# A change to a kernel

A Trainium2 kernel in raw Bass. Each change is traced through the code before it is run; then its result is given, and at the end why.

## The inputs

From the reference program:

~~~python
D_MODEL = 1024
BATCH = 1
SEQ = 256
DEPTH = 1
DEC_BATCH = 8
DEC_SEQ = 4
PAST_LEN = 2048
PAGE_SIZE = 128
ML_H = 4
ML_DK = 128
ML_DV = 128
ML_W = ML_H * ML_DV
MLSTM_CHUNK = 64
GD_H = 4
GD_DK = 128
GD_DV = 128
GD_W = GD_H * GD_DV
GD_CONV_CH = 2 * GD_H * GD_DK + GD_W
CONV_W = 4
GDN_CHUNK = 64
XA_H = 4
XA_DH = 128
XA_W = XA_H * XA_DH
MEM_LEN = 256
N_GROUPS = 4
EXPERTS_PER_GROUP = 4
N_EXPERTS = N_GROUPS * EXPERTS_PER_GROUP
TOP_K_IN_GROUP = 2
D_EXPERT = 512
EPS = 1e-6
IN_SIZES = (ML_H * ML_DK, ML_H * ML_DK, ML_W, ML_H, ML_H, ML_W,
            GD_CONV_CH, GD_H, GD_H, GD_W,
            XA_W,
            D_MODEL, D_MODEL, D_MODEL)
N_IN = sum(IN_SIZES)
kernel_name = 'hybrid_mlstm_gdn_memxattn_hmoe_step'
~~~

The reference program's inputs, by name, type and shape:

~~~text
x_prompt: float32 [1, 256, 1024]
x_sample: float32 [8, 4, 1024]
mem_prompt: float32 [1, 256, 1024]
cache_mem_k: float32 [1, 8, 256, 4, 128]
cache_mem_v: float32 [1, 8, 256, 4, 128]
state_mlstm_C: float32 [1, 8, 4, 128, 128]
state_mlstm_n: float32 [1, 8, 4, 128]
state_mlstm_m: float32 [1, 8, 4]
state_gdn_S: float32 [1, 8, 4, 128, 128]
state_gdn_conv: float32 [1, 8, 3, 1536]
norm_mix: float32 [1, 1024]
w_in: float32 [1, 1024, 7696]
b_igate: float32 [1, 4]
b_fgate: float32 [1, 4]
mlstm_norm: float32 [1, 512]
conv_w: float32 [1, 4, 1536]
a_log: float32 [1, 4]
dt_bias: float32 [1, 4]
gdn_norm: float32 [1, 128]
mem_norm: float32 [1, 1024]
w_mem_kv: float32 [1, 1024, 1024]
w_br_mlstm: float32 [1, 512, 1024]
w_br_gdn: float32 [1, 512, 1024]
w_br_xattn: float32 [1, 512, 1024]
w_out: float32 [1, 1024, 1024]
norm_ffn: float32 [1, 1024]
w_router_group: float32 [1, 1024, 4]
b_router_group: float32 [1, 4]
w_router_expert: float32 [1, 1024, 16]
b_router_expert: float32 [1, 16]
w_exp_gate: float32 [1, 16, 1024, 512]
w_exp_up: float32 [1, 16, 1024, 512]
w_exp_down: float32 [1, 16, 512, 1024]
final_norm: float32 [1024]
~~~

## The kernel

This version passes the check below. Parts that the changes do not touch are left out, as marked.

~~~python
from contextlib import ExitStack
import numpy as np
import concourse.bass as bass
from concourse import mybir
F32 = mybir.dt.float32
I32 = mybir.dt.int32
ALU = mybir.AluOpType
ACT = mybir.ActivationFunctionType
AX = mybir.AxisListType
D = 1024
KD = D // 128
SEQ, NB, DS = 256, 8, 4
NS = NB * DS
T = SEQ + NS
TILES = [(0, 128), (128, 128), (SEQ, NS)]
H, DH = 4, 128
W = H * DH
DA = DH + 1
L = 128
NP = SEQ // L
NCH = NP + NB
SUB = 64
CW = 4
CCH = 3 * W
NCT = CCH // 128
HIST = CW - 1
MEM = 256
G, EG = 4, 4
E = G * EG
SLOTS = 64
EPS = 1e-6
NEG = -1e30
RING, UNIT = 6, 4096
RING0 = 4
ATTN_SLOT = 3
NSCRAP = 40
ARENA, SMALL = 19056, 1515
QSCALE = DH ** -0.5
PASSES = -(-T // SLOTS)
LEVELS = 6
O_Q, O_K, O_V = 0, W, 2 * W
O_IF = 3 * W
O_MO = O_IF + 2 * H
O_GQKV = O_MO + W
O_GAB = O_GQKV + CCH
O_GOUT = O_GAB + 2 * H
O_XQ = O_GOUT + W
O_GATE = O_XQ + W
C_ID, C_NEGP, C_NEGS, C_LVL = 0, 128, 256, 288
C_SEL = C_LVL + LEVELS * 128
C_BROW = C_SEL + H * 128
C_BCOL = C_BROW + NB * NS
C_IOTA = C_BCOL + NB
C_TRI = C_IOTA + SLOTS
C_FIRST = C_TRI + 128
C_TID = C_FIRST + 3 * EG
# ... lines 57 to 63 stand in the diff
    t = np.zeros((128, C_ALL), np.float32)
    s, l = np.arange(128)[:, None], np.arange(128)[None, :]
    t[:, C_ID:C_ID + 128] = s == l
    t[:, C_NEGP:C_NEGP + 128] = np.where((s // L == l // L) & (s <= l), 0, NEG)
    t[:NS, C_NEGS:C_NEGS + NS] = np.where((s // DS == l // DS) & (s <= l), 0, NEG)[:NS, :NS]
    for k in range(LEVELS):
        n = 1 << k
        t[:, C_LVL + 128 * k:C_LVL + 128 * (k + 1)] = (s // n + 1 == l // n) & (l // n % 2 == 1)
    for h in range(H):
        t[h, C_SEL + 128 * h:C_SEL + 128 * (h + 1)] = 1
    for b in range(NB):
        t[:, C_BROW + NS * b:C_BROW + NS * (b + 1)] = np.arange(NS) // DS == b
        t[:, C_BCOL + b] = np.arange(128) % NS // DS == b
    t[:, C_IOTA:C_IOTA + SLOTS] = np.arange(SLOTS)
    t[:, C_TRI:C_TRI + 128] = s < l
# ... lines 79 to 84 stand in the diff
    return ap.to_broadcast(list(shape))
def build(nc, a, out):
    ctx = ExitStack()
    def sb(name, *shape):
        return ctx.enter_context(nc.sbuf_tensor(name, list(shape), F32))
    def sem(name):
        return ctx.enter_context(nc.semaphore(name))
    ring = sb("ring", 128, RING, UNIT)
    cst = sb("cst", 128, C_N)
    ones = sb("ones", 128, 128)
    hT = sb("hT", 128, KD, T)
    brT = [sb(f"brT{j}", 128, H, T) for j in range(3)]
    small = sb("small", 128, SMALL)
    arena = sb("arena", 128, ARENA)
    flag = ctx.enter_context(nc.sbuf_tensor("flag", [1, 1], I32))
    PS = ctx.enter_context(nc.psum_tensor("PS", [128, 8, 512], F32))
    ident = cst[:, C_ID:C_ID + 128]
    at = [0]
    def tiny(*shape):
        n = int(np.prod(shape[1:]))
        v = small[0:shape[0], at[0]:at[0] + n]
        at[0] += n
        assert at[0] <= SMALL
        if len(shape) == 3:
            v = v.rearrange("p (a b) -> p a b", b=shape[2])
        if len(shape) == 4:
            v = v.rearrange("p (a b c) -> p a b c", b=shape[2], c=shape[3])
        return v
    def place(start, *shape):
        n = int(np.prod(shape[1:]))
        assert start + n <= ARENA, (start, shape)
        v = arena[0:shape[0], start:start + n]
        if len(shape) == 3:
            v = v.rearrange("p (a b) -> p a b", b=shape[2])
        if len(shape) == 4:
            v = v.rearrange("p (a b c) -> p a b c", b=shape[2], c=shape[3])
        return v, start + n
    NV = 3 * KD + H + 1 + NB * H
    vecT = tiny(128, NV)
    tailT = tiny(128, NCT, HIST * (NB + 1))
    V_MIX, V_ML, V_GD, V_FFN = 0, KD, KD + H, KD + H + 1
    V_N0 = V_FFN + KD
    V_MEM = V_N0 + NB * H
    cwT = tiny(128, NCT, NB * HIST + CW)
    ss = tiny(128, 5)
    rstd = tiny(128, 5)
    gffn = tiny(128, KD)
    bias4 = tiny(H, 5)
    brb = tiny(128, 20)
# ... lines 134 to 142 left out
    COL_RS, COL_W, COL_IW, COL_EN, COL_G, COL_B, COL_EG, COL_KD = range(8)
    full = [sem(f"full{b}") for b in range(8)]
    free = [sem(f"free{b}") for b in range(8)]
    ring_full = [sem(f"ring_full{s}") for s in range(RING + 2)]
    uses, count = {}, [0] * 8
    def filled(name):
        b, n = uses[name]
        return full[b], n + 1
    def bank_of(name):
        return PS[:, uses[name][0], :]
    def freed(name):
        return free[uses[name][0]]
    dve_step, act_step = sem("dve_step"), sem("act_step")
    steps = {"dve": 0, "act": 0}
    def dstep(ins):
        steps["dve"] += 1
        ins.then_inc(dve_step, 1)
        nc.vector.wait_ge(dve_step, steps["dve"])
    def astep(ins):
        steps["act"] += 1
        ins.then_inc(act_step, 1)
        nc.scalar.wait_ge(act_step, steps["act"])
    S = {}
    def sg(name):
        if name not in S:
            S[name] = sem(name)
        return S[name]
    def taken(name):
        b, n = uses[name]
        return free[b], n + 1
    def lv(t, k):
        return LEVELS * t + k
    def spare(start, *shape):
        n = int(np.prod(shape[1:]))
        assert start + n <= (RING - RING0) * UNIT
        v = ring[0:shape[0], RING0:RING, :].rearrange("p a b -> p (a b)")[:, start:start + n]
        if len(shape) == 3:
            v = v.rearrange("p (a b) -> p a b", b=shape[2])
        if len(shape) == 4:
            v = v.rearrange("p (a b c) -> p a b c", b=shape[2], c=shape[3])
        return v, start + n
    KT, p = place(0, 128, H, MEM)
    memv, p = place(p, 128, 2, W)
    A0 = p
    xin, p = place(5828, 128, 5, D)
    memT, p = place(p, 128, KD, MEM)
    junk, p = place(p, 128, D)
    wg, p = place(p, 128, KD, 16)
    vrow, p = place(p, NV - KD, 128)
# ... lines 192 to 197 stand in the diff
    q_t, p = place(p, 128, 3, W)
    k_t, p = place(p, 128, 3, W)
    v_a, p = place(p, 128, 3, H * DA)
    mo, p = place(p, 128, 3, W)
    gout, p = place(p, 128, 3, W)
    M0 = p
    qTt, p = place(p, 128, W)
    kTt, p = place(p, 128, W)
    qwTt, p = place(p, 128, W)
    dT, p = place(p, 128, W)
    sT, p = place(p, 128, W)
    num, p = place(p, 128, W)
    Cp, p = place(p, 128, H, DA)
    k_stack, q = place(p, 128, DH)
    v_stack, _ = place(q, 128, DA)
    vblk, _ = place(M0, 128, NB, DA)
    sform, p = place(p + NB * DA + NB * NS, 128, 5, H * NS)
    rowG, _ = place(M0 + 5120, H, T)
    nrow, _ = place(M0 + 5408, NB * H + H, 128)
    gtmp, _ = place(M0 + 4608, 128, W)
    rset, _ = place(p - 640, H, T)
    early = [place(x, 128, 2, W)[0] for x in (B0, B0 + 3 * W, B0 + 6 * W, B0 + 6 * W + 3 * H * DA)]
    cvT, p = spare(0, 128, NCT, T)
    stmp, _ = spare(p, 128, 2, 4 * T)
    kT, p = spare(p, 128, W)
    qT, p = spare(p, 128, W)
    qdT, p = spare(p, 128, W)
    kbT, p = spare(p, 128, W)
    QKT, p = spare(p, 128, W)
    S0_ = p
    Cs, _ = spare((RING - RING0) * UNIT - H * NB * DA, 128, H, NB, DA)
    qwm, _ = place(M0 + NB * DA, 128, H, NB, NS)
    mixed, p = place(B0, 128, KD, T)
    sig, _ = place(p, 128, 2, T)
    B1 = p + 2 * W
    late_sig, p = place(B1 + H * NB * NS, 128, 6, T)
    assert p <= M0 - 3 * W
    mixT, _ = place(M0, 128, KD, T)
    def attn(start, *shape):
        n = int(np.prod(shape[1:]))
        assert start + n <= UNIT
        v = ring[0:shape[0], ATTN_SLOT, start:start + n]
        return (v.rearrange("p (a b) -> p a b", b=shape[2]) if len(shape) == 3 else v), start + n
    KTb, Vb = [None, None], [None] * 4
    KTb[0], p = attn(0, 128, H, MEM)
    KTb[1], p = attn(p, 128, H, MEM)
    spT, _ = attn(0, 128, 2, NB * 4 * NS)
    hcs, _ = attn(p, 128, 128)
    qm, p = attn(p, 128, H, NB * NS)
# ... lines 247 to 278 left out
    x2, p = place(ARENA - 3 * D, 128, 3, D)
# ... lines 280 to 283 left out
    xrows = nc.dram_tensor("moe_in", (2 * T, D), F32, kind="Internal").ap()
    zrows = nc.dram_tensor("moe_out", (2 * T, D), F32, kind="Internal").ap()
    slot_token = nc.dram_tensor("moe_token", (E * SLOTS, 1), mybir.dt.uint32, kind="Internal").ap()
    hT_flat = hT[:, :, :].rearrange("p a b -> p (a b)")
    PAIR_STEP = B1
    h2p, p = place(B0, 128, 3, D)
    assert p <= PAIR_STEP
    x2T = hT[:, :, :]
    hg, p = place(M0, 128, KD, 4 * SLOTS)
    assert PAIR_STEP + UNIT <= M0 and p <= ARENA - 3 * D
    xg0, p = place(UNIT, 128, D)
    assert p <= B0
    xg = [xg0, hT_flat[:, 0:D]]
    turned_w = [place(UNIT + D + T * j, 128, T)[0] for j in range(2)]
    assert UNIT + D + 2 * T <= B0
    tails = [brT[0][0:HIST * (NB + 1)].rearrange("p a b -> p (a b)")[:, 512 * g:512 * g + 512] for g in range(2)]
    tails.append(place(UNIT + D, HIST * (NB + 1), 512)[0])
    last_w = [hT_flat[:, 2 * D:2 * D + EG * SLOTS], place(B0 + 3 * D, 128, EG * SLOTS)[0],
              place(PAIR_STEP + UNIT, NS, EG * SLOTS)[0]]
    assert B0 + 3 * D + EG * SLOTS <= PAIR_STEP and PAIR_STEP + UNIT + EG * SLOTS <= M0
    yrows = ring[:, 2:4, :].rearrange("p a b -> p (a b)")[:, 0:3 * D].rearrange("p (t n) -> p t n", t=3)
    scaled = [xg[0][:, 0:512], xg[0][:, 512:1024], xg[1][:, 0:512]]
    gfin = cst[:, C_LVL + 512:C_LVL + 512 + D]
    assert C_LVL + 512 + D <= C_BCOL
    outp = [hT_flat[:, D:2 * D], brT[2][:, :, :].rearrange("p a b -> p (a b)")[:, 0:D]]
# ... lines 309 to 362 left out
    for kind, j, n in (("br", 0, 0), ("gate", 0, 0), ("gate", 0, 1), ("gate", 2, 0), ("br", 2, 0), ("gate", 2, 1),
# ... lines 364 to 367 left out
        else:
            units.append((("gate", j, n), cols_of(w_in, O_GATE + j * D + n * 512)))
# ... lines 370 to 382 left out
    GROUP = [("xT", j, (5, 6, 7, 5)[j]) for j in range(4)] + [("gu", e, e % 2) for e in range(4)]
# ... lines 384 to 422 left out
        before = UNIT_SLOT.count(s_)
# ... lines 424 to 491 left out
    def _(pe):
        def use(name, b):
            uses[name] = (b, count[b])
            if count[b]:
                pe.wait_ge(free[b], count[b])
            count[b] += 1
            return PS[:, b, :]
        def turn_rows(j, banks):
            n = NS if j == 2 else 128
            for hf, b in enumerate(banks):
                o = use(("xT", j, hf), b)
# ... lines 503 to 507 left out
        def run_ones(n):
            for _ in range(n):
                pe.matmul(PS[:, 5, 0:128], ones[:, :], ones[:, :], start=True, stop=True)
        pe.wait_ge(sg("ones"), 1)
        run_ones(9)
        pe.wait_ge(sg("id_in"), 16)
        pe.wait_ge(sg("xin3"), 16)
        turn_rows(3, (0, 1))
        pe.wait_ge(sg("mem_norm_in"), 16)
        o = use("memvec", 7)
        pe.transpose(o[:, 0:KD], memrow, ident[0:KD, 0:KD]).then_inc(full[7], 1)
        run_ones(2)
        pe.wait_ge(sg("xin4"), 16)
        turn_rows(4, (2, 3))
        pe.wait_ge(sg("vrow_in"), 16 * 5)
        o = use("vec", 6)
        pe.transpose(o[:, 0:NV - KD], vrow, ident[0:NV - KD, 0:NV - KD]).then_inc(full[6], 1)
        def samples(o, src, chunks, w, done):
            for k in range(chunks):
                for c in range(4):
                    ins = pe.matmul(o[NS * c:NS * c + NS, 0:128], src[:, k, SEQ:T], w(k)[:, 128 * c:128 * c + 128],
                                    start=(k == 0), stop=(k == chunks - 1))
            ins.then_inc(done, 1)
        def project(name, src, tiles, banks):
            pe.wait_ge(*unit_ready(name))
            for t, b in zip(tiles, banks):
                t0, n = TILES[t]
                o = use((name, t), b)
                if t == 2:
                    samples(o, src, KD, lambda k: unit(name)[:, 512 * k:512 * k + 512], full[b])
                    continue
                for k in range(KD):
                    ins = pe.matmul(o[0:n, :], src[:, k, t0:t0 + n], unit(name)[:, 512 * k:512 * k + 512],
                                    start=(k == 0), stop=(k == KD - 1))
                ins.then_inc(full[b], 1)
            unit_last[name] = (name, tiles[-1])
        oo = [use(("kvK", t), t) for t in range(2)]
        for half in range(2):
            for t in range(2):
                pe.wait_ge(*taken(("xT", 3 + t, half)))
                for k in range(4 * half, 4 * half + 4):
                    if t == 0 and k % 2 == 0:
                        pe.wait_ge(*(unit_ready("kvK") if k == 6 else (sg(f"kvK{k // 2}"), 16)))
                    ins = pe.matmul(oo[t], memT[:, k, 128 * t:128 * t + 128], unit("kvK")[:, 512 * k:512 * k + 512],
                                    start=(k == 0), stop=(k == KD - 1))
                if half:
                    ins.then_inc(full[t], 1)
        unit_last["kvK"] = ("kvK", 1)
        for j, banks in ((0, (4, 5)), (1, (7, 6)), (2, (4, 5))):
# ... lines 557 to 562 stand in the diff
            for h in range(2):
                for m in range(2):
                    ins = pe.transpose(o[:, 256 * h + 128 * m:256 * h + 128 * m + 128],
                                       memk[:, m, 128 * (2 * hf + h):128 * (2 * hf + h) + 128], ident)
            ins.then_inc(full[4 + hf], 1)
        pe.wait_ge(sg("crow_in"), 32)
        o = use("crow", 7)
        nr = NB * HIST + CW
# ... lines 571 to 584 stand in the diff
        pe.wait_ge(sg("rows"), 1)
        for j, (name, b) in enumerate((("cols", 7), ("dec", 6))):
            o = use(name, b)
            for t, (t0, n) in enumerate(TILES):
                ins = pe.transpose(o[0:n, 128 * t:128 * t + 128], STK[j][:, t0:t0 + n], ident)
            if j == 0:
                ins.then_inc(full[b], 1)
        pe.wait_ge(sg("ones"), 1)
        pe.wait_ge(sg("blk"), 1)
        pe.matmul(PS[:, 6, 384:384 + 2 * H * NCH], ones[64:64 + H, :], blk.rearrange("p j h c -> p (j h c)"),
                  start=True, stop=True).then_inc(full[6], 1)
        def in_chunks(t):
            n, m = TILES[t][1], min(L, TILES[t][1])
            return [(h, slice(c, c + m), slice(h * n + c, h * n + c + m)) for h in range(H) for c in range(0, n, m)]
        def in_blocks(t):
            n, m = TILES[t][1], min(SUB, TILES[t][1])
            return [(h, slice(c, c + m), slice(h * n + c, h * n + c + m)) for h in range(H) for c in range(0, n, m)]
        def spread_rows(name, b, row, t):
            t0, n = TILES[t]
            m = min(L, n)
            o = use(name, b)
            for h, r, hc in in_chunks(t):
                ins = pe.matmul(o[r, hc], cst[0:H, C_SEL + 128 * h:C_SEL + 128 * h + m],
                                row[:, t0 + r.start:t0 + r.stop], start=True, stop=True)
            ins.then_inc(full[b], 1)
        def turn(name, b, src, n):
            o = use(name, b)
            for h in range(H):
                ins = pe.transpose(o[:, h * n:(h + 1) * n], src[:, 128 * h:128 * h + 128], ident[0:n, 0:n])
            ins.then_inc(full[b], 1)
        def fill(k, halves=(0, 1)):
            b = 6 + k % 2
            u, c = f"g{k // 4}", k % 4
            if c == 0 and 0 in halves:
                pe.wait_ge(*unit_ready(u))
            if 0 in halves:
                use(("cv", k), b)
            o = bank_of(("cv", k))
            for kk in range(4 * halves[0], 4 * halves[-1] + 4):
                ins = pe.matmul(o[:, 0:T], unit(u)[:, 512 * kk + 128 * c:512 * kk + 128 * c + 128],
                                hT[:, kk, :], start=(kk == 0), stop=(kk == KD - 1))
            if 1 in halves:
                ins.then_inc(full[b], 1)
                unit_last[u] = ("cv", k)
        def fill_at(t, point):
            for k in FILL[t][point]:
                fill(k)
        def first_forms(t):
            n = TILES[t][1]
# ... lines 634 to 638 left out
        def query(h):
# ... lines 640 to 643 left out
            for kk in range(KD):
                ins = pe.matmul(o[:, 0:T], unit("xq")[:, 512 * kk + 128 * h:512 * kk + 128 * h + 128],
                                hT[:, kk, :], start=(kk == 0), stop=(kk == KD - 1))
# ... lines 647 to 702 left out
        for t, (t0, n) in enumerate(TILES):
# ... lines 704 to 722 left out
            for h, r, hc in in_chunks(t) if t < 2 else ():
                ins = pe.matmul(oo[h // 2][r, (h % 2) * DA:(h % 2 + 1) * DA], sx[r, hc],
                                v_a[r, t, h * DA:(h + 1) * DA], start=(h % 2 == 0), stop=(t == 0 and h % 2 == 1),
                                skip_group_check=True)
# ... lines 727 to 731 left out
            if t < 2:
                if t:
                    pe.wait_ge(*taken(("Cu", t - 1, 0)))
                    pe.wait_ge(*taken(("Cu", t - 1, 1)))
                    for h in range(H):
                        ins = pe.matmul(oo[h // 2][0:n, (h % 2) * DA:(h % 2 + 1) * DA], qwx[:, h * n:(h + 1) * n],
                                        Cp[:, h, :], start=False, stop=(h % 2 == 1), skip_group_check=True)
# ... lines 739 to 741 left out
                for h in range(H):
                    ins = pe.matmul(uu[h // 2][:, (h % 2) * DA:(h % 2 + 1) * DA],
                                    k_t[0:n, t, 128 * h:128 * h + 128], v_a[0:n, t, h * DA:(h + 1) * DA],
                                    start=(h % 2 == 0), stop=(h % 2 == 1), skip_group_check=True)
# ... lines 746 to 749 left out
            else:
                o = use(("num", t, 0), 4)
                pe.wait_ge(sg("qwm"), 1)
                for h in range(H):
                    pe.matmul(o[NS * h:NS * h + NS, 0:DA], sx[0:n, h * n:(h + 1) * n],
                              v_a[0:n, t, h * DA:(h + 1) * DA], start=True, stop=False, skip_group_check=True)
                for b in range(NB):
                    for h in range(H):
                        ins = pe.matmul(o[NS * h:NS * h + NS, 0:DA], qwm[:, h, b, :], Cs[:, h, b, :], start=False,
                                        stop=(b == NB - 1), skip_group_check=True)
# ... lines 760 to 781 left out
            else:
# ... lines 783 to 788 left out
                project("gout", hT, (0,), (7,))
# ... lines 790 to 808 left out
        project("gout", hT, (1,), (7,))
        turn_probabilities(1)
        project("gout", hT, (2,), (1,))
# ... lines 812 to 835 left out
        def gate_quarter(j, c, quarter):
# ... lines 837 to 843 left out
            for k in range(2 * quarter, 2 * quarter + 2):
                ins = pe.matmul(PS[:, b, 0:T], w[:, 512 * k + 128 * (c % 4):512 * k + 128 * (c % 4) + 128], hT[:, k, :],
# ... lines 846 to 849 left out
        def branch(j, c, b=7):
# ... lines 851 to 853 left out
            for k in range(H):
                ins = pe.matmul(o[:, 0:T], unit(("br", j))[:, D * k + 128 * c:D * k + 128 * c + 128], brT[j][:, k, :],
# ... lines 856 to 896 left out
        for t, (t0, n) in enumerate(TILES):
# ... lines 898 to 978 left out
            if t < 2:
# ... lines 980 to 982 left out
                for h in range(H):
                    ins = pe.matmul(o[:, hv[h]], Um[:, hc[h]], raw[:, 2, hv[h]], start=(h == 0),
                                    stop=(t == 0 and h == H - 1), skip_group_check=True)
                if t:
                    pe.wait_ge(*taken(("wT", t)))
                    pe.wait_ge(*taken(("So", t - 1)))
                    for h in range(H):
                        ins = pe.matmul(o[:, hv[h]], kbT[:, hc[h]], Sp[:, hv[h]], start=False, stop=(h == H - 1),
                                        skip_group_check=True)
                ins.then_inc(full[4], 1)
                part_at(t, "vn")
                if t:
                    pe.wait_ge(*taken(("qdT", t)))
                    o = use(("go", t), 1)
                    for h in range(H):
                        pe.matmul(o[:, hv[h]], qdT[:, hc[h]], Sp[:, hv[h]], start=(h == 0), stop=False,
                                  skip_group_check=True)
# ... lines 1000 to 1005 left out
                for h in range(H):
                    ins = pe.matmul(o[:, hv[h]], QKT[:, hc[h]], vn[:, hv[h]], start=(t == 0 and h == 0),
                                    stop=(h == H - 1), skip_group_check=True)
# ... lines 1009 to 1011 left out
            else:
# ... lines 1013 to 1018 left out
                for b in range(NB):
                    for h in range(H):
                        pe.matmul(o[hp[h], 0:DH], qdm[:, h, b, :], Ss[h][:, b, :], start=(b == 0), stop=False,
                                  skip_group_check=True)
                o2 = use("vn2", 4)
                for h in range(H):
                    pe.matmul(o2[hp[h], 0:DH], Um[0:n, hc[h]], raw[0:n, 2, hv[h]], start=True, stop=False,
                              skip_group_check=True)
                pe.wait_ge(sg("nwm"), 1)
                for b in range(NB):
                    for h in range(H):
                        ins = pe.matmul(o2[hp[h], 0:DH], nwm[:, h, b, :], Ss[h][:, b, :], start=False,
                                        stop=(b == NB - 1), skip_group_check=True)
# ... lines 1032 to 1034 left out
                for h in range(H):
                    ins = pe.matmul(o[hp[h], 0:DH], QKT[0:n, hc[h]], vns[:, hv[h]], start=False, stop=True,
                                    skip_group_check=True)
# ... lines 1038 to 1040 left out
        for which in rest_of(parts_done):
# ... lines 1042 to 1071 left out
        def logit_part(t, k):
            t0, n = TILES[t]
            g, m = k % 4, 32 if k < KD - 1 else 20
            return pe.matmul(bank_of(("lgT", t))[32 * g:32 * g + m, 0:n], wr_flat[:, 20 * k:20 * k + m],
                             x2T[:, k, t0:t0 + n], start=(k < 4), stop=(k >= 4), skip_group_check=True)
# ... lines 1077 to 1112 left out
        def rank_part(t, u):
            n, m = TILES[t][1], TILES[u][1]
            return pe.matmul(bank_of("late_rank" if t == 1 else "rank")[0:n, E * t:E * t + E], cst[0:n, C_TRI:C_TRI + n] if u == t else ones[0:m, 0:n],
                             msk[0:m, u, :], start=(u == 0), stop=(u == t), skip_group_check=True)
        def pick_part(t, k):
            hf, c = divmod(k, 4)
            return pe.matmul(gbank("xT", hf)[:, 128 * c:128 * c + 128],
                             h2p[:, t, 512 * hf + 128 * c:512 * hf + 128 * c + 128], pick[:, t, :],
                             start=(t == 0 and c == 0), stop=(t == 1), skip_group_check=True)
        def early_picks(chunks):
            for k in chunks:
                if k % 4 == 0:
                    pe.wait_ge(*gtaken("xT", k // 4, 0, 0))
                for t in (0, 2):
                    pick_part(t, k)
        def last_picks():
            for k in range(KD):
                ins = pick_part(1, k)
                if k % 4 == 3:
                    ins.then_inc(gfull("xT", k // 4), 1)
# ... lines 1133 to 1201 left out
        def turn_slots(pr_, p, g):
# ... lines 1203 to 1205 left out
            for hf in range(2):
                pe.wait_ge(*gtaken("xT", 2 * pr_ + hf, p, g))
                o = gbank("xT", 2 * pr_ + hf)
# ... lines 1209 to 1211 left out
                ins.then_inc(gfull("xT", 2 * pr_ + hf), 1)
# ... lines 1213 to 1302 left out
        def gate_up(e, p, g):
# ... lines 1304 to 1310 left out
            for k in range(KD):
                if e % 2 == 0 and k % 4 == 0:
                    pe.wait_ge(*moved("xT", e + k // 4, p, g))
# ... lines 1314 to 1328 left out
        def last_down(p):
# ... lines 1330 to 1333 left out
            for hf in range(2):
# ... lines 1335 to 1337 left out
                for nn in range(2):
                    for cc in range(2):
                        c = 2 * hf + cc
                        for x in range(2):
                            w = gunit("d", 2 + x, g)[:, D * c + 512 * nn:D * c + 512 * nn + 512]
                            ins = pe.matmul(gbank("dn", 2 + nn)[64 * x:64 * x + 64, :],
                                            actT[2 + x][:, 128 * cc + 64 * hf:128 * cc + 64 * hf + 64], w,
                                            start=(c == 0), stop=(c == 3), skip_group_check=True)
                    if hf:
                        ins.then_inc(gfull("dn", 2 + nn), 1)
        def down(pr_, p, g):
            for e in (2 * pr_, 2 * pr_ + 1):
                pe.wait_ge(*moved("aT", e, p, g))
            if (g, pr_) == (G - 1, 1):
                last_down(p)
                return
            for nn in range(2):
                for x in range(2):
                    pe.wait_ge(*gready("d", 2 * pr_ + x, p, g))
                pe.wait_ge(*gtaken("dn", 2 * pr_ + nn, p, g))
                o = gbank("dn", 2 * pr_ + nn)
                for c in range(4):
                    hf, cc = c // 2, c % 2
                    for x in range(2):
                        w = gunit("d", 2 * pr_ + x, g)[:, D * c + 512 * nn:D * c + 512 * nn + 512]
                        ins = pe.matmul(o[64 * x:64 * x + 64, :],
                                        actT[2 * pr_ + x][:, 128 * cc + 64 * hf:128 * cc + 64 * hf + 64], w,
                                        start=(c == 0), stop=(c == 3))
                ins.then_inc(gfull("dn", 2 * pr_ + nn), 1)
        for g in range(G):
            group(0, g)
        pe.wait_ge(sg("flag"), 1)
        most = pe.value_load(flag[0:1, 0:1], min_val=0, max_val=T)
        with pe.If(most > SLOTS):
            with pe.Fori(1, PASSES) as p:
                for g in range(G):
                    group(p, g)
    @block.sync
    def _(sp):
        def load_unit(n, name, src):
            sp.dma_start(unit(name).rearrange("p (c n) -> p c n", c=src.shape[1]), src) \
                .then_inc(ring_full[UNIT_SLOT[n]], 16)
        sp.dma_start(ident, a["table"][:, C_ID:C_ID + 128]).then_inc(sg("id_in"), 16)
        for j in (3, 4):
            sp.dma_start(xin[:, j, :], a["mem_prompt"][0, 128 * (j - 3):128 * (j - 2), :]).then_inc(sg(f"xin{j}"), 16)
        for k in range(0, KD, 2):
            sp.dma_start(unit("kvK")[:, 512 * k:512 * k + 1024].rearrange("p (c n) -> p c n", c=2),
                         units[0][1][:, k:k + 2, :]).then_inc(ring_full[0] if k == 6 else sg(f"kvK{k // 2}"), 16)
        for j, (t0, n) in enumerate(TILES):
            x = a["x_prompt"][0, t0:t0 + n, :] if j < 2 else a["x_sample"].rearrange("b s d -> (b s) d")
            sp.dma_start(xin[0:n, j, :], x).then_inc(sg(f"xin{j}"), 16)
        load_unit(1, *units[1])
        sp.dma_start(cst[:, C_NEGP:C_N], a["table"][:, C_NEGP:C_N]).then_inc(sg("cst_in"), 16)
        sp.dma_start(wg[:, :, 0:8], w_in[:, O_IF:O_IF + 8].rearrange("(c p) n -> p c n", p=128)) \
# ... lines 1392 to 1397 stand in the diff
            kind, e = G_PAIRS[g][j]
            return gfilled("gu", e, p, g) if kind == "gu" else gfilled("dn", 2 * e + 1, p, g)
        def depth_half(dst, half):
            return dst.rearrange("p (c n) -> p c n", c=KD)[:, KD // 2 * half:KD // 2 * (half + 1), :]
        def load_pair(q, p):
            first = isinstance(p, int)
            g, j = divmod(q, 6)
            kind, e = G_PAIRS[g][j]
            s_ = PAIR_SLOTS[q % NPAIR]
            if first and q == NPAIR:
                sp.wait_ge(sg("half_read"), 1)
                both = (("g", a["w_exp_gate"][0, e]), ("u", a["w_exp_up"][0, e]))
                for kd_, w in both:
                    sp.dma_start(depth_half(gunit(kd_, e, 0), 0), w.rearrange("(p c) n -> p c n", p=128)[:, 0:KD // 2, :]) \
                        .then_inc(sg("first_half"), 16)
                sp.wait_ge(*last_reader(0, p))
                for kd_, w in both:
                    sp.dma_start(depth_half(gunit(kd_, e, 0), 1), w.rearrange("(p c) n -> p c n", p=128)[:, KD // 2:, :]) \
                        .then_inc(ring_full[gslot(kd_, e, 0)], 16)
                return
            if q >= NPAIR:
                sp.wait_ge(*last_reader(q - NPAIR, p))
            elif not first and s_ == 2:
                sp.wait_ge(sg("passed"), p)
            elif not first:
                sp.wait_ge(*last_reader(q - NPAIR + 6 * G, p - 1))
            elif s_ == 4:
                sp.wait_ge(sg("Ss_out"), 16 * H)
            elif s_ == 6:
                sp.wait_ge(*filled(("hbT", 2)))
                sp.wait_ge(sg("kv_out"), 32)
            else:
                for x in (s_, s_ + 1):
                    sp.wait_ge(*filled(unit_last[units[slot_before[x]][0]]))
            for kd_, ex in ((("g", e), ("u", e)) if kind == "gu" else (("d", 2 * e), ("d", 2 * e + 1))):
                if first and (q, kd_) == (0, "u"):
                    sp.wait_ge(sg("mixed"), KD)
                w = a[{"g": "w_exp_gate", "u": "w_exp_up", "d": "w_exp_down"}[kd_]][0, EG * g + ex]
                dst = gunit(kd_, ex, g)
                if q == 6 * G - 1:
                    sp.dma_start(dst[:, 0:2 * D], down_rows(w, 0)).then_inc(sg("d_half"), 16)
                elif kd_ == "d":
                    sp.dma_start(dst.rearrange("p (h m) -> p h m", h=2),
                                 w.rearrange("(h p c) n -> p h (c n)", h=2, c=2)) \
                        .then_inc(ring_full[gslot(kd_, ex, g)], 16)
                else:
                    sp.dma_start(dst.rearrange("p (c n) -> p c n", c=8), w.rearrange("(p c) n -> p c n", p=128)) \
                        .then_inc(ring_full[gslot(kd_, ex, g)], 16)
            if q == 6 * G - 1:
                for ex in (2, 3):
                    sp.dma_start(gunit("d", ex, g)[:, 2 * D:4 * D], down_rows(a["w_exp_down"][0, EG * g + ex], 1)) \
# ... lines 1449 to 1452 left out
        for n, (name, src) in enumerate(units[2:], 2):
# ... lines 1454 to 1458 left out
            if unit_no["gout"] <= n < unit_no["gout"] + 2:
                r = T * (n - unit_no["gout"])
                sp.dma_start(zrows[r:r + T, :].rearrange("(p c) n -> p c n", p=96), bc(zrow[0:96], 96, T // 96, D)) \
# ... lines 1462 to 1480 left out
    def _(pool):
# ... lines 1482 to 1488 left out
        pool.dma_start(rset, a["table"][0:H, C_RST:C_RST + T]).then_inc(small_in, 16)
# ... lines 1490 to 1601 left out
        def gather_rows(p):
            for pr_ in range(2):
                pool.wait_ge(*gfilled("xT", 2 * pr_ + 1, p, G - 1))
# ... lines 1605 to 1616 left out
        def slots_group(p, g):
            if g == 0:
                for pr_ in () if isinstance(p, int) else range(2):
                    read_slots(pr_, p, 0)
                for pr_ in range(2):
                    pool.wait_ge(*gfilled("xT", 2 * pr_ + 1, p, 0))
                    read_slots(pr_, p, 1)
            for pr_ in range(2):
                if g + 2 < G:
                    pool.wait_ge(*gfilled("xT", 2 * pr_ + 1, p, g + 1))
# ... lines 1627 to 1664 left out
    def _(act):
# ... lines 1666 to 1675 left out
        for i, j in enumerate((3, 4, 0, 1, 2)):
# ... lines 1677 to 1679 left out
            astep(run(rstd[0:n, j:j + 1], ss[0:n, j:j + 1], ACT.Ln, scale=1.0 / D, bias=EPS))
# ... lines 1681 to 1939 left out
        for which in rest_of({"G": parts_done["G"], "B": len(BRANCHES)}):
# ... lines 1941 to 1943 left out
        def rms_x2(t, n, where):
            astep(run(where[0:n, :], x2[0:n, t, :], ACT.Square, accum_out=rst[0:n, t:t + 1]))
            astep(run(rst[0:n, t:t + 1], rst[0:n, t:t + 1], ACT.Ln, scale=1.0 / D, bias=EPS))
# ... lines 1947 to 1971 left out
        def group(p, g):
# ... lines 1973 to 1994 left out
            def norm(i, t):
# ... lines 1996 to 2001 left out
                run(rst[0:n, t:t + 1], half_ss2[0:n, t:t + 1], ACT.Ln, scale=1.0 / D, bias=half_bias[0:n, t:t + 1]) \
# ... lines 2003 to 2045 left out
                half_sigmoid(3)
                act_out(2)
                act_out(3)
                act.preload_act_table_set("natural_log_exp_and_others")
                down_out(1)
                act.wait_ge(*gfilled("dn", 3, p, g))
                run(outp[1][:, 512:1024], gbank("dn", 3), ACT.Copy).then_inc(gfree("dn", 3), 1)
                for t in range(3):
                    n = TILES[t][1]
                    act.wait_ge(*lmoved(*tokens_use(1, 0, t), p))
                    ins = run(yrows[0:n, t, 512:1024], x2[0:n, t, 0:512], ACT.Square, accum_out=half_ss[0:n, t:t + 1])
                    ins.then_inc(sg("half_ss"), 1)
                for i, t in enumerate(LAST_ORDER):
                    norm(i, t)
                first_out(0, 2)
                first_out(1, 3)
        for g in range(G):
            group(0, g)
        act.wait_ge(sg("flag"), 1)
        most = act.value_load(flag[0:1, 0:1], min_val=0, max_val=T)
        with act.If(most > SLOTS):
            with act.Fori(1, PASSES) as p:
                act.preload_act_table_set("exp_and_others")
                for g in range(G):
                    group(p, g)
    @block.vector
    def _(dve):
        tt, ts, stt = dve.tensor_tensor, dve.tensor_scalar, dve.scalar_tensor_tensor
        cp = dve.tensor_copy
        marks = [0]
        def mark(sem_, n=1):
            marks[0] = (marks[0] + 1) % NSCRAP
            dve.memset(scrap[:, marks[0]:marks[0] + 1], 0.0).then_inc(sem_, n)
        dve.wait_ge(*filled("memvec"))
        cp(vecT[:, V_MEM:V_MEM + KD], bank_of("memvec")[:, 0:KD]).then_inc(freed("memvec"), 1)
        dve.wait_ge(*taken("memvec"))
        for j in (3, 4, 0, 1, 2):
            n = NS if j == 2 else 128
            if j == 0:
                dve.wait_ge(*filled("vec"))
                cp(vecT[:, 0:NV - KD], bank_of("vec")[:, 0:NV - KD]).then_inc(freed("vec"), 1)
                dve.wait_ge(*taken("vec"))
                for i, (_, m) in enumerate(TILES):
                    dve.wait_ge(sg("rstd"), i + 1)
                    ts(xin[0:m, i, :], xin[0:m, i, :], rstd[0:m, i:i + 1], None, ALU.mult).then_inc(sg("x_norm"), 1)
            for hf in range(2):
                g0 = (V_MEM if j > 2 else V_MIX) + 4 * hf
                dst = memT[:, 4 * hf:4 * hf + 4, 128 * (j - 3):128 * (j - 2)] if j > 2 else \
                    hT[:, 4 * hf:4 * hf + 4, TILES[j][0]:TILES[j][0] + n]
# ... lines 2095 to 2100 stand in the diff
        dve.wait_ge(sg("small_in"), 16 * 9)
        dve.wait_ge(*filled("gates"))
        gt = bank_of("gates")
        dve.wait_ge(sg("ones"), 3)
        ts(ROW_Z[:, 0, :], gt[32:32 + H, 0:T], bias4[:, 1:2], None, ALU.add)
        dstep(ts(ROW_Z[:, 1, :], gt[64:64 + H, 0:T], bias4[:, 2:3], None, ALU.add))
        stt(ROW_E, ROW_Z, -1.0, ROW_Z, ALU.mult, ALU.min).then_inc(sg("rowZ"), 1)
        dstep(ts(ROW_I, gt[0:H, 0:T], bias4[:, 0:1], None, ALU.add))
        dve.wait_ge(sg("rowB"), 1)
        dstep(ts(ROW_B, ROW_B, 1.0, None, ALU.add))
        dve.reciprocal(STK_B, ROW_B).then_inc(freed("gates"), 1)
        dve.wait_ge(sg("rowL"), 1)
        dstep(stt(ROW_F, ROW_Z[:, 0, :], 0.0, ROW_E[:, 0, :], ALU.min, ALU.subtract))
        dstep(stt(ROW_A, ROW_Z[:, 1, :], 0.0, ROW_E[:, 1, :], ALU.max, ALU.add))
        dstep(ts(ROW_A, ROW_A, bias4[:, 4:5], -1.0, ALU.mult, ALU.mult))
        dve.wait_ge(sg("cst_in"), 16)
        dstep(dve.tensor_tensor_scan(ROW_BC, rset, ROW_F, 0.0, ALU.mult, ALU.add))
        dstep(dve.tensor_tensor_scan(ROW_G, rset, ROW_A, 0.0, ALU.mult, ALU.add))
        dstep(dve.tensor_tensor_scan(ROW_M[:, 0:SEQ], ROW_F[:, 0:SEQ], ROW_I[:, 0:SEQ], 0.0, ALU.add, ALU.max))
        def steps_of(r):
            return r[:, SEQ:T].rearrange("p (b s) -> p b s", b=NB)
        def chunks_of(r):
            return r[:, 0:SEQ].rearrange("p (c s) -> p c s", c=SEQ // L)
        fs, is_, ms = steps_of(ROW_F), steps_of(ROW_I), steps_of(ROW_M)
        for s in range(DS):
            dstep(tt(ms[:, :, s], m0 if s == 0 else ms[:, :, s - 1], fs[:, :, s], ALU.add))
            dstep(tt(ms[:, :, s], ms[:, :, s], is_[:, :, s], ALU.max))
        dstep(tt(ROW_RS, ROW_I, ROW_BC, ALU.subtract))
        dstep(tt(ROW_RL, ROW_BC, ROW_M, ALU.subtract))
        nch = SEQ // L
        for part, c, n in ((chunks_of, nch, L), (steps_of, NB, DS)):
            rl, rs, g, m = part(ROW_RL), part(ROW_RS), part(ROW_G), part(ROW_M)
            tt(part(ROW_W), rs, bc(rl[:, :, n - 1:n], H, c, n), ALU.add)
            tt(part(ROW_KD), bc(g[:, :, n - 1:n], H, c, n), g, ALU.subtract)
            if c == nch:
                tt(part(ROW_IW)[:, 1:, :], rl[:, 1:, :], bc(m[:, 0:c - 1, n - 1:n], H, c - 1, n), ALU.add)
                cp(part(ROW_IW)[:, 0, :], rl[:, 0, :])
            else:
                ins = tt(part(ROW_IW), rl, bc(m0.unsqueeze(2), H, c, n), ALU.add)
        ins.then_inc(sg("rowX"), 1)
        dve.wait_ge(sg("x_norm"), 3)
        for t, (t0, n) in enumerate(TILES):
            va = v_a[0:n, t, :].rearrange("p (h v) -> p h v", h=H)
            dve.wait_ge(*filled(("v", t)))
            dve.memset(va[:, :, DH:DA], 1.0)
            if t < 2:
                ins = cp(va[:, :, 0:DH], bank_of(("v", t)).rearrange("p (h v) -> p h v", h=H))
            else:
                for h in range(H):
                    ins = cp(va[:, h, 0:DH], bank_of(("v", t))[NS * h:NS * h + NS, 0:DH])
# ... lines 2151 to 2162 left out
        cp(cis.rearrange("p c (b s) -> p c b s", b=NB)[:, :, :, 0:HIST],
# ... lines 2164 to 2167 left out
        for t, (t0, n) in enumerate(TILES):
            for j, name in enumerate(("cols", "dec")):
                src = bank_of(name)[0:n, 128 * t:128 * t + 128].rearrange("p (q f) -> p q f", f=32)[:, :, 0:H]
                ins = cp(cols[0:n, t, 4 * j:4 * j + 4, :], src)
# ... lines 2172 to 2178 left out
        dstep(cp(dec, bank_of("dec")[:, 384:384 + H * NCH].rearrange("p (h c) -> p h c", h=H)))
        cp(gl, bank_of("dec")[:, 384 + H * NCH:384 + 2 * H * NCH].rearrange("p (h c) -> p h c", h=H)) \
# ... lines 2181 to 2212 left out
        for t, (t0, n) in enumerate(TILES):
# ... lines 2214 to 2220 left out
            else:
                for h in range(H):
                    cp(v_stack[NS * h:NS * h + NS, :], v_a[0:n, t, h * DA:(h + 1) * DA])
# ... lines 2224 to 2229 left out
            if t:
                dve.wait_ge(*filled(("qwT", t)))
                cp(qwx[:, 0:H * n], bank_of(("qwT", t))[:, 0:H * n]).then_inc(freed(("qwT", t)), 1)
# ... lines 2233 to 2241 left out
            def update(t):
                for g in range(2):
# ... lines 2244 to 2249 left out
                    else:
                        ins = cp(Cp[:, 2 * g:2 * g + 2, :],
# ... lines 2252 to 2254 left out
            if t < 2:
# ... lines 2256 to 2259 left out
                if t == 1:
                    cp(nst[:, NB * H:], Cp[:, :, DH]).then_inc(sg("Cp"), 1)
            else:
                dve.wait_ge(sg("Cs_in"), 16 * H)
                dstep(cp(Cs[:, :, :, DH], vecT[:, V_N0:V_N0 + NB * H].rearrange("p (b h) -> p h b", h=H)))
# ... lines 2265 to 2287 left out
                for h in range(H):
                    dve.wait_ge(*taken(("Cs", h, 2)))
                    cp(nst[:, h:NB * H:H], Cs[:, h, :, DH]).then_inc(sg("Cs"), 1)
                mark(sg("nst"), 1)
            dve.wait_ge(sg("num_in"), t + 1)
            if t < 2:
                for g in range(2):
                    cp(hs4[0:n, 0, 2 * g:2 * g + 2],
# ... lines 2296 to 2298 left out
            else:
                for h in range(H):
                    ins = cp(hs4[0:n, 0, h:h + 1], bank_of(("num", t, 0))[n * h:n * h + n, DH:DA])
# ... lines 2302 to 2318 left out
        cp(tl[:, :, 0, :], cin[:, :, SEQ:SEQ + HIST])
        cp(tl[:, :, 1:, :], cis.rearrange("p c (b s) -> p c b s", b=NB)[:, :, :, DS:DS + HIST]) \
# ... lines 2321 to 2439 left out
        for t, (t0, n) in enumerate(TILES):
# ... lines 2441 to 2452 left out
            cp(kbT[:, 0:H * n], bank_of(("kbT", t))[:, 0:H * n]).then_inc(freed(("kbT", t)), 1)
            if t:
                dve.wait_ge(*filled(("qdT", t)))
                cp(qdT[:, 0:H * n], bank_of(("qdT", t))[:, 0:H * n]).then_inc(freed(("qdT", t)), 1)
# ... lines 2457 to 2523 left out
            if t < 2:
# ... lines 2525 to 2540 left out
                else:
                    ins = cp(Sp, bank_of(("So", t)))
# ... lines 2543 to 2563 left out
        for which in rest_of(parts_done):
# ... lines 2565 to 2617 left out
        def lgT_out(t):
            t0, n = TILES[t]
            dve.wait_ge(*filled(("lgT", t)))
            cp(lgT[:, t0:t0 + n], bank_of(("lgT", t))[:, 0:n]).then_inc(sg("lgT"), 1)
# ... lines 2622 to 2664 left out
        def slots_out(pr_, p, g, halves=(0, 1)):
            for hf in halves:
                j = 2 * pr_ + hf
                dve.wait_ge(*gfilled("xT", j, p, g))
                tt(hg[:, 4 * hf:4 * hf + 4, 128 * pr_:128 * pr_ + 128], gbank("xT", j).rearrange("p (c l) -> p c l", c=4),
                   bc(gffn[:, 4 * hf:4 * hf + 4].unsqueeze(2), 128, 4, 128), ALU.mult).then_inc(gfree("xT", j), 1)
# ... lines 2671 to 2704 left out
        for t, (t0, n) in enumerate(TILES):
            ins = cp(rkm[0:n, t, :], bank_of("late_rank" if t == 1 else "rank")[0:n, E * t:E * t + E])
# ... lines 2707 to 2734 left out
        cp(flag[0:1, 0:1], rt1[0:1, 11, 0:1]).then_inc(sg("flag"), 1)
# ... lines 2736 to 2797 left out
        def down_out(pr_, p, g):
# ... lines 2799 to 2801 left out
            cp(outp[pr_][:, 512:1024], gbank("dn", 2 * pr_ + 1)).then_inc(gfree("dn", 2 * pr_ + 1), 1)
        def group(p, g, step):
# ... lines 2804 to 2850 left out
            else:
# ... lines 2852 to 2858 left out
                ts(half_bias, half_ss, 1.0 / D, EPS, ALU.mult, ALU.add).then_inc(sg("half_bias"), 1)
# ... lines 2860 to 2888 left out
_OUTS = [("y_prompt", (1, SEQ, D)), ("y_sample", (NB, DS, D)),
# ... lines 2890 to 2894 left out
def kernel(**inputs):
# ... lines 2896 to 2904 left out
    a["table"] = nc.dram_tensor("in_table", (128, C_ALL), F32, kind="ExternalInput").ap()
# ... lines 2906 to 2910 left out
~~~

## The check

Each version is built for the chip and then run in the instruction-level simulator with its race detector on. The run must end, and the outputs must be finite and agree with the reference within bounds. A version can fail by a data race, a semaphore race, a deadlock, NaN or inf, wrong values, a read of memory that it has not written, or a refusal by the build. The simulator fills memory that was never written with NaN and refuses most reads of bytes that still belong to an earlier tile. The race detector takes semaphore waits and drains, with what follows from them, as order. Queue order serves between TensorE's matmuls and transposes, except in the row-tile case below; on another engine it does not order a compute instruction's write after an earlier compute instruction's read, whatever the distance. It also counts as data races, when nothing orders them, two engines on one PSUM bank and 32-partition quadrant, reads included; two matmuls from different row tiles of one tiling mode into one bank and quadrant; and two Pool instructions in which different Q7 cores both read or both write the same 16 partitions, the cores being counted from each operand's start partition. A wait on an engine's compute instruction covers its earlier compute instructions. Most reads of SBUF or PSUM bytes last written under another tensor's name are refused, padding included.

## Change 1, to the kernel above

~~~diff
--- before.py
+++ after.py
@@ -57,7 +57,8 @@
 C_N = C_TID + 3
 C_RST = C_N
 C_Z = C_RST + T
-C_ALL = C_Z + D
+C_SUM = C_Z + D
+C_ALL = C_SUM + 128
 NONE = 4096.0
 PASS_STEPS, POOL_TICKS = 15, 20
 def constants():
@@ -79,6 +80,8 @@
     n = np.arange(T)
     t[:, C_RST:C_RST + T] = np.where(n < SEQ, n % L != 0, n % DS != 0)
     t[:, C_FIRST:C_FIRST + 3 * EG] = np.arange(3 * EG) % EG != 0
+    for c in range(4 * H):
+        t[c:128:32, C_SUM + 32 * (c // H) + c % H] = 1
     t[:, C_TID:C_TID + 3] = np.arange(128)[:, None] + 128 * np.arange(3)
     return t
 def bc(ap, *shape):
@@ -192,6 +195,8 @@
     memrow, p = place(p, KD, 128)
     crow, p = place(p, NB * HIST + CW, CCH)
     memk, p = place(p, 128, 2, W)
+    part_sum, p = place(p, 128, 128)
+    gate_parts, p = place(p, 128, T)
     cin, p = place(A0, 128, NCT, HIST + SEQ)
     cis, p = place(p, 128, NCT, NB * (HIST + DS))
     B0 = p
@@ -557,6 +562,15 @@
             pe.wait_ge(sg("x_norm"), j + 1)
             turn_rows(j, banks)
         project("kvV", memT, (0, 1), (2, 3))
+        pe.wait_ge(*taken(("xT", 2, 1)))
+        pe.wait_ge(sg("wg_in"), 32)
+        wg_flat = wg.rearrange("p c n -> p (c n)")
+        o = use("gate_parts", 6)
+        for k in range(KD):
+            g, m = k % 4, 32 if k < KD - 1 else 16
+            ins = pe.matmul(o[32 * g:32 * g + m, 0:T], wg_flat[:, 16 * k:16 * k + m], hT[:, k, :],
+                            start=(k < 4), stop=(k >= 4), skip_group_check=True)
+        ins.then_inc(full[6], 1)
         pe.wait_ge(*taken(("kvK", 1)))
         for hf in range(2):
             o = use(("KT", hf), 4 + hf)
@@ -571,14 +585,10 @@
         for c in range(NCT):
             ins = pe.transpose(o[:, c * nr:(c + 1) * nr], crow[:, 128 * c:128 * c + 128], ident[0:nr, 0:nr])
         ins.then_inc(full[7], 1)
-        pe.wait_ge(*taken(("xT", 2, 1)))
-        pe.wait_ge(sg("wg_in"), 32)
+        pe.wait_ge(sg("wg_in"), 48)
+        pe.wait_ge(*taken("gate_parts"))
         o = use("gates", 6)
-        for k in range(KD):
-            for j in range(4):
-                ins = pe.matmul(o[32 * j:32 * j + 4, 0:T], wg[:, k, 4 * j:4 * j + 4], hT[:, k, :],
-                                start=(k == 0), stop=(k == KD - 1))
-        ins.then_inc(full[6], 1)
+        pe.matmul(o[:, 0:T], part_sum, gate_parts, start=True, stop=True).then_inc(full[6], 1)
         for u, name in enumerate(("q", "k", "v", "mo")):
             b0 = 3 * (u % 2)
             project(name, hT, (0, 1, 2), (b0, b0 + 1, b0 + 2))
@@ -1392,6 +1402,7 @@
             .then_inc(sg("wg_in"), 16)
         sp.dma_start(wg[:, :, 8:16], w_in[:, O_GAB:O_GAB + 8].rearrange("(c p) n -> p c n", p=128)) \
             .then_inc(sg("wg_in"), 16)
+        sp.dma_start(part_sum, a["table"][:, C_SUM:C_SUM + 128]).then_inc(sg("wg_in"), 16)
         zrow = a["table"][:, C_Z:C_Z + D].unsqueeze(1)
         def last_reader(q, p):
             g, j = divmod(q, 6)
@@ -2095,6 +2106,8 @@
                 dve.wait_ge(*filled(("xT", j, hf)))
                 tt(dst, bank_of(("xT", j, hf))[:, 0:4 * n].rearrange("p (c l) -> p c l", c=4),
                    bc(vecT[:, g0:g0 + 4].unsqueeze(2), 128, 4, n), ALU.mult).then_inc(freed(("xT", j, hf)), 1)
+        dve.wait_ge(*filled("gate_parts"))
+        cp(gate_parts, bank_of("gate_parts")[:, 0:T]).then_inc(freed("gate_parts"), 1)
         dve.wait_ge(*filled("crow"))
         cp(cwT, bank_of("crow")[:, 0:NCT * (NB * HIST + CW)].rearrange("p (c r) -> p c r", c=NCT)) \
             .then_inc(freed("crow"), 1)
~~~

### Trace

1. Hunks in order.
- Constants: C_SUM goes in after the zero block (C_ALL grows by 128).
- constants(): ones are set in the C_SUM columns.
- Arena: part_sum (128 columns) and gate_parts (T = 288 columns) follow memk.
- PE: eight matmuls into bank 6 named "gate_parts", after waits on xT(2,1) and wg_in 32.
- PE: the old 32 gate matmuls become one, after waits on wg_in 48 and taken("gate_parts").
- SP: a third DMA, into part_sum, increments wg_in by 16.
- DVE: a copy of gate_parts from PSUM to SBUF before the crow copy, incrementing free[6].

2. Table. C_Z stays at C_RST + T, so `a["table"][:, C_Z:C_Z + D]` is unchanged, and cst still loads only up to C_N. C_SUM spans 128 columns and the DRAM table has C_ALL columns. For c = 0, rows 0, 32, 64, 96 get a one in column 0. For c = 5, rows 5, 37, 69, 101 get it in column 32 + 1 = 33. For c = 15, rows 15, 47, 79, 111 get it in column 99. Rows with offset 16 to 31 in a quadrant stay zero.

3. Arena sum from 5828: xin ends at 10948, memT 12996, junk 14020, wg 14148. NV = 24 + 4 + 1 + 32 = 61, and vrow ends at 14276 whatever its row count. memrow ends at 14404, crow 15940, memk 16964, part_sum 17092, gate_parts 17380. The limit is 19056 elements, which leaves 1676 elements or 6704 bytes. It fits.

4. Who else uses 16964 to 17380? M0 = 5828 + 1536 + 1536 + 1548 + 1536 + 1536 = 13520. Then num ends at 16592, Cp at 17108, k_stack at 17236, v_stack at 17365. rset starts at 19036 − 640 = 18396 and gtmp at 18128, so neither touches it. Printed DVE writes of Cp and v_stack come after `dve.wait_ge(*filled("gates"))`, and the one reader of part_sum and gate_parts is that gates matmul. The wait orders those writes. All are views of "arena", so no name changes. The row buffers' placement and any Pool or ACT writer of k_stack are left out.

5. Arithmetic of the partials. At k = 0, g = 0, m = 32: columns 0..31 of wg_flat hold chunk 0's 16 gates and then chunk 1's 16. Output rows 0..15 are real, and rows 16..31 are a finite by-product. At k = 3, columns 48..79 go to rows 96..127. At k = 6, columns 96..127 end exactly at wg's width. At k = 7, m = 16, columns 112..127 go to rows 96..111. Rows 112..127 keep the k = 3 by-product. part_sum has zeros on every by-product row, so finite times zero adds nothing.

6. Accumulation flags. k = 0..3 start in quadrants 0..3, each clearing only its own bank and quadrant by the Trainium skill's PSUM page. k = 4..7 add in the same quadrants. The k = 7 write names 96..111, whose bits k = 3 set. Every operand spans 128 input partitions, so no two row tiles differ. The bank is fully written over 128 × 288 before DVE copies it, so there is no unwritten read.

7. The final product: `pe.matmul(o[:, 0:T], part_sum, gate_parts, ...)` gives row 32j + i the sum over g of row 32g + 4j + i. DVE reads gt[0:4], gt[32:36] and gt[64:68] as before, and the fourth gate block is at row 96, matching the old layout. Values agree up to float32 order. 288 fp32 columns fit one bank.

8. Bank 6 counts. vec is use 1, xT(1,1) is use 2, gate_parts becomes use 3, gates use 4. DVE increments free[6] for vec, for xT(1,1), then at the new copy. `taken("gate_parts")` asks for 3, which the copy supplies. That same wait makes the gate_parts SBUF data visible to PE. hT: taken xT(2,1) is DVE's last product of the j loop, so it covers the earlier ones.

9. Can the two engines block each other? DVE finishes the j loop, then waits filled gate_parts. PE reaches those matmuls after kvV, whose banks 2 and 3 were freed by DVE at j = 4. PE's crow transpose comes later, and DVE's crow wait is later too. The orders match, so no cycle shows.

10. Now wg_in. SP issues back to back, with no wait between:
`wg[:, :, 0:8]` +16, `wg[:, :, 8:16]` +16, `part_sum` +16.
PE's first wait is `pe.wait_ge(sg("wg_in"), 32)`, and the second is 48. Before the change, 32 was the total of all increments, so only both loads together could meet it. Now the total is 48. Which increments make 32? Loads one and two do, but so do load one and part_sum, or partial counts of all three.

11. Does the SP queue rule out the other combinations? The skill's DMA page says completion is not FIFO per issuing engine, and that two DMAs in flight on one semaphore can let a wait pass before the earlier one has landed. The shapes make it plausible: each wg load moves 1024 runs of 32 bytes, while part_sum moves 128 runs of 512 bytes. Is there another event that ties part_sum's issue to PE's first wait? SP's printed lines place it immediately after the second load, with no wait. PE's preceding waits (x_norm, taken xT) concern other DMAs, through separate semaphores xin0..4. Nothing orders the third increment after the 32 wait.

12. Do other printed waits take partial totals of concurrent loads? kvK's quarter loads use separate names (`sg(f"kvK{k // 2}")`), and vrow_in is awaited at 16*5 and crow_in at 32. None of these shows a partial total being safe. The 48 wait itself is sound, but comes after all eight wg reads.

13. Weighing. The data consequence is a read of wg columns that may not have landed, which is also an unordered access. The root is a wait of 32 that different increments can meet, visible on every schedule to a detector that checks waits against possible increments. Space, banks, flags and sums close. The forecast is a semaphore race on wg_in at the first partial-sum matmul, with a data race on wg as the second reading of the same fault.

Verdict before the run: it fails with a semaphore race (chance of passing: 9 in 100).

### Result

The version failed with a semaphore race.

~~~text
SemaphoreRace: PE (I-165) waits for semaphore $136 wg_in >= 32, which can be met by SP (I-4130) (incremented it to 16), SP (I-4131) (incremented it to 32) and also by SP (I-4131) (incremented it to 32), SP (I-4132) (incremented it to 48): on hardware the wait may pass after either.
~~~

## Trying a fix

Steps 10 and 11 found this fault. The message's PE wait is `pe.wait_ge(sg("wg_in"), 32)`; SP I-4130, I-4131 and I-4132 are the two `wg` loads and the `part_sum` load, taking `wg_in` to 48. The first wait has to ask for that total.

~~~diff
--- before.py
+++ after.py
@@ -564,5 +564,5 @@
         project("kvV", memT, (0, 1), (2, 3))
         pe.wait_ge(*taken(("xT", 2, 1)))
-        pe.wait_ge(sg("wg_in"), 32)
+        pe.wait_ge(sg("wg_in"), 48)
         wg_flat = wg.rearrange("p c n -> p (c n)")
         o = use("gate_parts", 6)
@@ -586,5 +586,4 @@
             ins = pe.transpose(o[:, c * nr:(c + 1) * nr], crow[:, 128 * c:128 * c + 128], ident[0:nr, 0:nr])
         ins.then_inc(full[7], 1)
-        pe.wait_ge(sg("wg_in"), 48)
         pe.wait_ge(*taken("gate_parts"))
         o = use("gates", 6)
~~~

The sum of all three increments is 48, so no subset can meet the wait, and both `wg` halves and `part_sum` have landed before the first partial product. The later matmul on the same engine needs no second wait. SP issues all three loads without depending on PE's products, so no cycle arises. The remaining risk is a left-out user of arena columns 16964 to 17380, or a second fault that the first one hid. Chance of passing: 84 in 100.

The patched version passed the check.

The run confirms that the first PE wait for 48 clears the race and that no second fault shows in the check; the version was not run on a chip. The patch cures the fault and keeps the whole change. It gives up an overlap: the eight partial products now wait for `part_sum`, which only the later gates matmul reads. A semaphore of its own for that load would keep the overlap.

## Why change 1 failed

A wait for a count names particular DMAs only if no other set of increments can reach that count first. The Trainium skill's DMA page gives the ground: completion is not FIFO per issuing engine, and DMAs in flight on one semaphore can fill each other's count. Before the change the wait asked for the whole total of the two `wg` loads.

The fault is real on a chip: the matmuls could read columns of `wg` that have not landed and produce wrong gates (not run).

The trace in hindsight. The forecast before the run of the change was right. Step 10 decided it by listing which increments make 32 once the total is 48, and step 11 closed the escape through SP's queue order. Steps 3 and 8, on the arena ends and the bank 6 uses, hold on a recount. Step 4 left the row buffers' placement and Pool or ACT writers of `k_stack` open on left-out lines; the pass of the patched version, which keeps that layout, shows that the check finds no fault there. Step 13's data race on `wg` is the same fault seen in the data, and it is gone in the patched version as well.

To carry over. When a DMA is added to a semaphore that already counts other unordered DMAs, recount the total and check every existing wait on it: a wait below the new total, with all of them in flight, no longer names particular loads.
